# A change to a kernel

A Trainium2 kernel in raw Bass. Each change is traced through the code before it is run; then its result is given, and at the end why.

## The inputs

From the reference program:

~~~python
D_MODEL = 1024
BATCH = 1
SEQ = 512
DEPTH = 1
N_BRANCH = 4
MIX = D_MODEL // 4
ML_HEADS = 4
ML_DH = MIX // ML_HEADS
ML_CHUNK = 64
GLA_HEADS = 4
GLA_DH = MIX // GLA_HEADS
GLA_RANK = 16
GLA_TAU = 16.0
GLA_CHUNK = 16
CONF_WIDTH = 31
SC_WIDTH = 3
FFN_WIDTH = 3
FFN_HIDDEN = ((8 * D_MODEL // 3 + 255) // 256) * 256
EPS = 1e-6
IN_SPLITS = (
    ("ml_q", MIX), ("ml_k", MIX), ("ml_v", MIX), ("ml_o", MIX),
    ("ml_i", ML_HEADS), ("ml_f", ML_HEADS),
    ("gla_q", MIX), ("gla_k", MIX), ("gla_v", MIX), ("gla_r", MIX), ("gla_a", GLA_RANK),
    ("conf", 2 * MIX),
    ("sc", 3 * MIX),
    ("gate", N_BRANCH * D_MODEL),
)
IN_WIDTH = sum(w for _, w in IN_SPLITS)
POOL_WIDTH = D_MODEL // 2
POOL_GROUPS = 4
POOL_GROUP_DIM = POOL_WIDTH // POOL_GROUPS
POOL_WINDOWS = (2, 4, 8, 16)
N_HEADS = 8
HEAD_DIM = 64
ATTN_WIDTH = N_HEADS * HEAD_DIM
ROT_DIM = HEAD_DIM // 4
ROPE_THETA = 500000.0
IDX_HEADS = 8
IDX_DIM = 64
TOPK_MAX = 256
Q_BLOCK = 128
def setup_inputs(seed=0):
    out = dict(first_inputs(seed))
    for name, value in second_inputs(seed + 1).items():
        if name != "x":
            out[name + "_2"] = value
    return out
def setup_inputs(seed=0):
    import zlib
    import numpy as np
    out = dict(_drawn_inputs(seed))
    spreads = {}
    factors = {'tm_post_g': 3.066,
     'cm_post_g': 3.112,
     'ml_i_bias': 64.0,
     'ml_norm_g': 7.443,
     'gla_a_bias': 6.866,
     'gla_norm_g': 6.089,
     'conf_dw_b': 8.0,
     'conf_ln_g': 6.412,
     'conf_ln_b': 34.152,
     'conf_out_b': 25.09,
     'merge_gate_b': 8.0,
     'conv_b_2': 4.422,
     'norm_mix_g_2': 2.955,
     'norm_ffn_g_2': 3.384}
    for name, (base, spread) in spreads.items():
        noise = np.random.default_rng([zlib.crc32(name.encode()), seed]).standard_normal(out[name].shape)
        drawn = base * np.exp(spread * noise) if base else spread * noise
        out[name] = __import__('jax').numpy.asarray(drawn.astype(out[name].dtype))
    for name, factor in factors.items():
        out[name] = (out[name] * factor).astype(out[name].dtype)
    return out
~~~

## The kernel

This version passes the check below. Parts that the changes do not touch are left out, as marked.

~~~python
import numpy as np
import concourse.bass as bass
from concourse import mybir
from contextlib import ExitStack
FP32 = mybir.dt.float32
F32R = mybir.dt.float32r
U32 = mybir.dt.uint32
ALU = mybir.AluOpType
ACT = mybir.ActivationFunctionType
AX = mybir.AxisListType
P = 128
D = 1024
S = 512
KT = D // P
TT = S // P
MIX = D // 4
MT = MIX // P
HD = 64
# ... lines 19 to 24 left out
FT = FF // P
# ... lines 26 to 31 left out
UNIT = 2048
ADA_SUMMED = (KT, 4, 6, 6)
# ... lines 34 to 66 left out
    def put(name, a):
        at, n = CONST_AT[name]
        at += 2 * S if name in ("rope_cos", "rope_sin") else 0
        out[:a.shape[0], at:at + n] = a
# ... lines 71 to 95 left out
        self.bank, self.n, self.full = bank, n, None
# ... lines 97 to 100 left out
        self.order = []
# ... lines 102 to 119 left out
def program(nc, A, out):
    ctx = ExitStack()
    with ctx:
# ... lines 123 to 125 left out
        def sem(name):
            if name not in sems:
                sems[name] = ctx.enter_context(nc.semaphore(name))
            return sems[name]
        raw = [sb(f"w_raw{i}", [P, UNIT]) for i in range(2)]
        w_hi = [sb(f"w_hi{i}", [P, UNIT], F32R) for i in range(2)]
        w_lo = [sb(f"w_lo{i}", [P, UNIT], F32R) for i in range(2)]
        x = sb("x", [P, KT, S])
        h_hi = sb("h_hi", [P, KT, S], F32R)
        h_lo = sb("h_lo", [P, KT, S], F32R)
        y_hi = sb("y_hi", [P, 4, S], F32R)
        y_lo = sb("y_lo", [P, 4, S], F32R)
# ... lines 138 to 141 left out
        sq = sb("sq", [P, 2, S])
        rstd = sb("rstd", [P, S])
        tbuf = sb("tbuf", [P, 2, S])
# ... lines 145 to 148 left out
        work = sb("work", [P, WORK])
        bank = [ctx.enter_context(nc.psum_tensor(f"bank{b}", [P, 512], FP32)) for b in range(8)]
        def area(at, *shape):
            n = int(np.prod(shape))
            assert at + n <= WORK, (at, n)
            v = work[:, at:at + n]
            if len(shape) == 2:
                v = v.rearrange("p (a b) -> p a b", a=shape[0])
            if len(shape) == 3:
                v = v.rearrange("p (a b c) -> p a b c", a=shape[0], b=shape[1])
            return v
# ... lines 160 to 233 left out
        loaded = [sem("w_loaded0"), sem("w_loaded1"), sem("down_in2"), sem("down_in3")]
        hi_done = sem("w_hi_done")
        parted = [sem("w_parted0"), sem("w_parted1")]
        w_used = sem("w_used")
        full = [sem(f"bank_full{b}") for b in range(8)]
# ... lines 239 to 244 left out
        def wait_free(pe, t, i=0):
            if t.n > 1:
                pe.wait_ge(read[t.bank], t.n - 1 + i)
        def done(ins, t):
            ins.then_inc(t.full[0], 1)
        def release(ins, t):
            ins.then_inc(read[t.bank], 1)
        class Chain:
            def __init__(self, eng, name):
                self.eng, self.sem, self.n = eng, sem(name), 0
            def tick(self, ins):
                ins.then_inc(self.sem, 1)
                self.n += 1
# ... lines 258 to 280 stand in the diff
        def stage(j):
            return area(FT * S + 10 * S + j % 2 * S, S)
        def pair_of(j):
# ... lines 284 to 303 stand in the diff
        PAIRS = TT * NH2 // 2
# ... lines 305 to 319 left out
        tiles, T = Tiles(), {}
# ... lines 321 to 409 left out
        for name, per, step in [(n, 2, 1) for n in ("sc", "conf", "ml", "gla", "gate0", "gate1", "gate2", "gate3", "q", "k",
                                                    "v", "iq", "gp", "ga", "wo2")] + \
                [("up1", 2, 2), ("up2", 2, 2), ("ifa", 1, 1), ("ikw", 1, 1), ("yp", 4, 1), ("ya", 4, 1)] + \
                [(f"y{b}", 8, 1) for b in range(4)]:
# ... lines 414 to 422 stand in the diff
        for k, t in enumerate(T["ss2"] + T["ss4"] + T["ss5"]):
            t.full = (sem("ss_done"), k + 1, 0)
        for qt in range(TT):
            T["o"][qt].full = (sem("at_pv"), (qt + 1) * NH2, 0)
        for j in range(4):
            T["ada0"][j].full = (sem("ada_turned"), 2 * j + 2, 0)
        T["ada1"][0].full = (sem("ada_turned"), 20, 0)
        T["ada2"][0].full = (sem("ada_turned"), 24, 0)
# ... lines 431 to 433 left out
        def _(sp):
# ... lines 435 to 437 left out
            def put(u, dst, src):
                sp.dma_start(dst, src).then_inc(loaded[place(u)], 16)
# ... lines 440 to 522 left out
            column_units("gate1", w, C_GATE + D)
            row_unit(U["y1"], A["w_gla_out"][0], 0)
            for k in range(4):
# ... lines 526 to 533 stand in the diff
                    if g < 2:
                        before(u)
                    elif g == 3:
                        sp.wait_ge(sem("hid"), FT + 1)
# ... lines 538 to 548 stand in the diff
                    for hh in range(2):
                        rows = X[hh * HD + half * 8:hh * HD + half * 8 + 8]
# ... lines 551 to 559 left out
            def rotary_out(name, X, last):
                wait_read(sp, last)
# ... lines 562 to 618 left out
            def lo(u):
                pool.wait_ge(hi_done, u + 1)
                pool.tensor_tensor(w_lo[u % 2][:, :], raw[u % 2][:, :], w_hi[u % 2][:, :].bitcast(FP32), ALU.subtract)\
                    .then_inc(parted[u % 2], 1)
# ... lines 623 to 698 left out
        def _(act):
            ch = Chain(act, "act_step")
            vector_load(act, 0)
# ... lines 702 to 710 stand in the diff
                act.preload_act_table_set("natural_log_exp_and_others")
# ... lines 712 to 716 left out
            def norm_hi(shift=None, cs=range(KT)):
                for c in cs:
# ... lines 719 to 721 left out
                    act.activation(h_hi[:, c, :], tbuf[:, c % 2, :], ACT.Identity, bias=b).then_inc(sem("h_hi"), 1)
            def y_split(src, k, n):
                act.wait_ge(sem("y_src"), n)
                act.activation(y_hi[:, k, :], src, ACT.Copy).then_inc(sem("y_hi"), 1)
# ... lines 726 to 734 left out
                    act.wait_ge(sem("y_lo"), 8)
# ... lines 736 to 767 left out
                    act.activation(h_hi[:, c, :], bank[t.bank][:, :], ACT.Identity, **kw).then_inc(sem("h_hi"), 1)
                    act.wait_ge(sem("h_hi"), hn[0])
# ... lines 770 to 860 left out
                act.activation(y_hi[:, 2 + c, :], cf_acc[:, c, :], ACT.Copy).then_inc(sem("y_hi"), 1)
# ... lines 862 to 878 left out
            act.wait_ge(sem("y_lo"), 6)
# ... lines 880 to 939 left out
                    act.activation(h_hi[:, c, :], merged[:, c, :], ACT.Copy).then_inc(sem("h_hi"), 1)
# ... lines 941 to 945 left out
            def row_square(name, n):
                t = T[name][n]
                wait_full(act, t)
                act.activation(sq[:, n % 2, :], bank[t.bank][:, :], ACT.Square, accum_out=y_sums[:, n:n + 1]).then_inc(sem("rows_sq"), 1)
            def row_factor(name, tt):
                r = y_factor[:, tt:tt + 1]
                act.wait_ge(sem("rows_summed"), ROWS_BEFORE[name] + tt + 1)
                ch.link(act.activation(r, r, ACT.Ln, scale=1.0 / D, bias=eps))
                act.activation(r, r, ACT.Exp, scale=-0.5).then_inc(sem("rows_rms"), 1)
            def row_scaled(name, tt):
                t = T[name][2 * tt]
                act.wait_ge(sem("rows_rms"), ROWS_BEFORE[name] + tt + 1)
                release(act.activation(rows_of(name)[:, tt, 0:S], bank[t.bank][:, :], ACT.Copy, scale=y_factor[:, tt:tt + 1]), t)
            def rows(name, tt):
                row_square(name, 2 * tt)
                row_square(name, 2 * tt + 1)
                row_factor(name, tt)
# ... lines 963 to 974 left out
                    act.activation(h_hi[:, c, half_of(b)], h_t[:, c % 2, :], ACT.Identity, bias=mod[:, 3 * KT + c:3 * KT + c + 1])                       .then_inc(sem("h_hi"), 1)
# ... lines 976 to 980 left out
                    act.activation(h_hi[:, c, half_of(b)], h_t[:, 2 + c % 2, :], ACT.Identity, **kw).then_inc(sem("h_hi"), 1)
# ... lines 982 to 1015 left out
            ffn_hi_of_pair(1, (5,))
# ... lines 1017 to 1022 stand in the diff
                def part_hi(d, i=0):
                    act.wait_ge(sem("hid"), 2 * d + 3 + BEFORE[n] * (FT + 1) + i * 2)
                    if d >= 2:
                        act.wait_ge(w_used, down + d - 1 + i)
                    k = 2 * (d % 2)
                    act.activation(y_hi[:, k:k + 2, :].rearrange("p a b -> p (a b)"), work[:, bass.ds(i * (2 * S) + d * 2 * S, 2 * S)],
                                   ACT.Copy).then_inc(sem("down_hi" + n), 1)
                def up_units(i, last=False, begun=False):
                    if begun:
                        split(up + 2)
                    for k in range(2):
                        if last and k and n == "1":
                            down_hi(0)
# ... lines 1036 to 1042 stand in the diff
                            if deferred:
                                wait_read(act, t, i)
                                src = scaled[:, k, part, :]
# ... lines 1046 to 1048 left out
                            at = COLUMN[taps[2]] + part * FT + k
                            kw = {}
                            if bias:
# ... lines 1052 to 1110 stand in the diff
                part_hi(2)
                with act.Fori(0, 4) as i:
                    for d in (2, 3):
                        split(down + d + 1, i * 2, 2)
                        part_hi(d + 1, i * 2)
# ... lines 1116 to 1122 stand in the diff
                    act.activation(h_hi[:, c, half_of(b)], x[:, c, half_of(b)], ACT.Identity, scale=col("norm_mix_g_2", c))\
                       .then_inc(sem("h_hi"), 1)
# ... lines 1125 to 1145 stand in the diff
            split(U["iq"])
# ... lines 1147 to 1156 left out
            act.activation(gl_low[0:NH2, 0:S], bank[t.bank][HD:HD + NH2, :], ACT.Copy, scale=float(NH2) ** -0.5).then_inc(sem("iw_rows"), 1)
# ... lines 1158 to 1218 left out
                    .then_inc(sem("y_hi"), 1)
# ... lines 1220 to 1286 left out
        def _(pe):
# ... lines 1288 to 1522 left out
                pe.wait_ge(sem("y_lo"), n)
# ... lines 1524 to 1625 left out
            def rows_turned(name, res, b, ns=range(4)):
                for i in ns:
                    if i == ns[0]:
                        for n in range(4 * b, 4 * b + 4):
                            wait_read(pe, T[name][n])
                    t = T[res][4 * b + i]
                    wait_free(pe, t)
                    for c in (2 * i, 2 * i + 1):
                        for m in range(2):
                            at = (c % 2) * HALF + m * P
                            mm = pe.transpose(bank[t.bank][:, at:at + P], rows_of(name)[:, 2 * b + m, c * P:(c + 1) * P], ident)
                    done(mm, t)
# ... lines 1638 to 1663 left out
            def ffn(n, behind=None):
                up, down = U["up" + n], U["down" + n]
                def up_part(b, m, ks):
                    weights_ready(up + m)
                    for k in ks:
                        pe.wait_ge(sem("h_ready"), hseen[0] + KT * b + k + 1)
                        for part in range(2):
# ... lines 1671 to 1673 left out
                            hi, lo = (y_hi, y_lo) if m else (w_hi[up % 2], w_lo[up % 2])
# ... lines 1675 to 1700 left out
                def down_unit(d, i=0, first=False, last=False, behind=None):
# ... lines 1702 to 1707 left out
                    for c, t in enumerate(T["down" + n]):
# ... lines 1709 to 1720 left out
                        if last:
                            done(mm, t)
                        if behind:
# ... lines 1724 to 1770 stand in the diff
                with pe.Fori(0, 4) as i:
                    for d in (2, 3):
# ... lines 1773 to 1779 stand in the diff
                if k == 0:
                    wait_free(pe, t)
                for n in range(2):
                    mm = three(bank[t.bank][:, half_of(n)], u, k * 256 + n * P, P, h_hi[:, k, half_of(b)], h_lo[:, k, half_of(b)],
                               k == 0 and n == 0, k == KT - 1, True)
# ... lines 1785 to 1800 stand in the diff
                        pool_part(1, k, m)
# ... lines 1802 to 1849 left out
                        pe.wait_ge(sem("y_lo"), 8 + POOL_G)
# ... lines 1851 to 1901 left out
            pe.wait_ge(sem("y_lo"), 8 + POOL_G + TT)
# ... lines 1903 to 1922 left out
        def _(dve):
            ch = Chain(dve, "dve_step")
            def lo(u, i=0):
                dve.wait_ge(hi_done, u + 1 + i)
                dve.tensor_tensor(w_lo[u % 2][:, :], raw[u % 2][:, :], w_hi[u % 2][:, :].bitcast(FP32), ALU.subtract)\
                   .then_inc(parted[u % 2], 1)
# ... lines 1929 to 1940 left out
                        dve.wait_ge(sem("h_hi"), hn[0])
# ... lines 1942 to 1946 left out
                dve.wait_ge(sem("y_hi"), n)
                dve.tensor_tensor(y_lo[:, k, :], src, y_hi[:, k, :].bitcast(FP32), ALU.subtract).then_inc(sem("y_lo"), 1)
# ... lines 1949 to 1982 left out
                dve.wait_ge(sem("h_hi"), hn[0])
# ... lines 1984 to 2164 left out
            def product(c):
                return rstd[:, :] if c % 3 == 2 else tbuf[:, c % 3, :]
# ... lines 2167 to 2172 left out
                dve.wait_ge(sem("h_hi"), hn[0])
# ... lines 2174 to 2184 left out
                        dve.wait_ge(sem("y_lo"), 4)
# ... lines 2186 to 2328 left out
            def row_sum(name, tt):
                dve.wait_ge(sem("rows_sq"), 2 * (ROWS_BEFORE[name] + tt) + 2)
                dve.tensor_tensor(y_factor[:, tt:tt + 1], y_sums[:, 2 * tt:2 * tt + 1], y_sums[:, 2 * tt + 1:2 * tt + 2], ALU.add)\
                   .then_inc(sem("rows_summed"), 1)
            def row_scaled(name, tt, halves=(0, 1)):
                dve.wait_ge(sem("rows_rms"), ROWS_BEFORE[name] + tt + 1)
                for half in halves:
                    t = T[name][2 * tt + half]
                    release(dve.tensor_scalar(rows_of(name)[:, tt, half * S:(half + 1) * S], bank[t.bank][:, :], y_factor[:, tt:tt + 1], None, ALU.mult), t)
            def x_gained(res, k, b, c):
                i, m = divmod(c, 2)
                t = T[res][4 * b + i]
                wait_full(dve, t)
                dve.scalar_tensor_tensor(out=x[:, c, half_of(b)], in0=bank[t.bank][:, m * HALF:(m + 1) * HALF], scalar=gain[:, k, c:c + 1],
                                         in1=x[:, c, half_of(b)], op0=ALU.mult, op1=ALU.add).then_inc(sem("x_ready"), 1)
                if m:
                    dve.wait_ge(sem("x_ready"), k * KT + KT * b + c + 1)
                    dve.nop().then_inc(read[t.bank], 1)
# ... lines 2347 to 2365 left out
                dve.wait_ge(sem("h_hi"), hn[0] + KT * b + HI_ORDER[b].index(c + 1) + 1)
# ... lines 2367 to 2370 left out
                dve.wait_ge(sem("h_hi"), hn[0] + KT * b + HI_ORDER[b].index(c) + 1)
# ... lines 2372 to 2414 left out
            ffn_t(1, 7)
# ... lines 2416 to 2421 stand in the diff
                def part_lo(d, i=0):
                    dve.wait_ge(sem("down_hi" + n), d + 1 + i)
                    k = 2 * (d % 2)
                    flat = lambda a: a[:, k:k + 2, :].rearrange("p a b -> p (a b)")
                    dve.tensor_tensor(flat(y_lo), work[:, bass.ds(i * (2 * S) + d * 2 * S, 2 * S)], flat(y_hi).bitcast(FP32),
                                      ALU.subtract).then_inc(sem("down_lo" + n), 1)
                def up_units(i, last=False, begun=False, sums=0):
                    if begun:
# ... lines 2430 to 2443 stand in the diff
                            part_lo(k)
                        if deferred:
                            for part in range(2):
# ... lines 2447 to 2449 left out
                        for tap in (1, 0):
                            for part in range(2):
                                t, c = T["up" + n][2 * k + part], cbuf[:, k, part, :]
                                src = scaled[:, k, part, :] if deferred else bank[t.bank][:, :]
                                if tap:
                                    dve.wait_ge(sem("center"), i * 4 + (BEFORE[n] * 2 * FT + 2 * k + part + 1))
                                else:
                                    dve.wait_ge(sem("tap"), i * 4 + (BEFORE[n] * 2 * FT + 2 * k + part + 1))
# ... lines 2458 to 2467 left out
                def down_sums(i, k):
# ... lines 2469 to 2473 left out
                    dve.wait_ge(made, i * 6 + (3 * k - 5))
# ... lines 2475 to 2481 stand in the diff
                        dve.wait_ge(sem("down_lo1"), 2 * j - 2)
# ... lines 2483 to 2523 stand in the diff
                    wait_read(dve, T["ada2"][0])
# ... lines 2525 to 2531 left out
                else:
                    with dve.Fori(1, PAIR - 1) as i:
# ... lines 2534 to 2558 stand in the diff
                part_lo(2)
# ... lines 2560 to 2566 left out
            def low_part(c, gains, tok=slice(0, S)):
                hn[0] += 1
                dve.wait_ge(sem("h_hi"), hn[0])
                dve.scalar_tensor_tensor(out=h_lo[:, c, tok], in0=x[:, c, tok], scalar=gains[:, c:c + 1], in1=h_hi[:, c, tok].bitcast(FP32),
# ... lines 2571 to 2597 stand in the diff
                    mixed_low(1, c - 1)
            mixed_low(1, KT - 1)
            dve.wait_ge(sem("x_sq"), KT)
            flat = lambda a: a.rearrange("p a b -> p (a b)")
# ... lines 2602 to 2632 left out
                dve.wait_ge(sem("y_hi"), 8 + g + 1)
                ins = dve.scalar_tensor_tensor(out=y_lo[:, g, :], in0=bank[t.bank][:, :], scalar=col("pool_scale_2", g),
                                               in1=y_hi[:, g, :].bitcast(FP32), op0=ALU.mult, op1=ALU.subtract)
                ins.then_inc(sem("y_lo"), 1)
                dve.wait_ge(sem("y_lo"), 8 + g + 1)
# ... lines 2638 to 2759 left out
                dve.wait_ge(sem("y_hi"), 8 + POOL_G + qt + 1)
                tok = slice(qt * P, (qt + 1) * P)
                dve.tensor_tensor(y_lo[:, :, tok], bank[t.bank][:, :].rearrange("p (a b) -> p a b", a=4), y_hi[:, :, tok].bitcast(FP32),
                                  ALU.subtract).then_inc(sem("y_lo"), 1)
                dve.wait_ge(sem("y_lo"), 8 + POOL_G + qt + 1)
# ... lines 2765 to 2863 left out
~~~

## The check

Each version is built for the chip and then run in the instruction-level simulator with its race detector on. The run must end, and the outputs must be finite and agree with the reference within bounds. A version can fail by a data race, a semaphore race, a deadlock, NaN or inf, wrong values, a read of memory that it has not written, or a refusal by the build. The simulator fills memory that was never written with NaN and refuses most reads of bytes that still belong to an earlier tile.

## Change 1, to the kernel above

~~~diff
--- before.py
+++ after.py
@@ -258,23 +258,28 @@
                 return self.n
             def link(self, ins):
                 self.eng.wait_ge(self.sem, self.tick(ins))
+        PAIR = FT // 2
+        FIRST_OF = [(g,) for g in range(PAIR)]
+        SECOND_OF = [tuple(range(a, min(a + 2, PAIR))) for a in range(0, PAIR, 2)]
+        THIRD_OF = [tuple(range(a, min(a + 4, PAIR))) for a in range(0, PAIR, 4)]
+        PAIRS_OF = FIRST_OF + SECOND_OF + THIRD_OF
+        DOWN_UNITS, THIRD = len(PAIRS_OF), PAIR + len(SECOND_OF)
         U, unit = {}, 0
         for name, n in [("sc", 3), ("conf", 2), ("ifa", 1), ("ml", 4), ("gate3", 4), ("y3", 1), ("gla", 4),
                         ("gate2", 4), ("y2", 1), ("gate0", 4), ("y0", 1), ("gate1", 4), ("y1", 1),
-                        ("wo", 4), ("up1", FT), ("down1", FT),
+                        ("wo", 4), ("up1", FT), ("down1", DOWN_UNITS),
                         ("pool", 2), ("iq", 2), ("ikw", 1), ("q", 2), ("k", 2), ("v", 2), ("gp", 4), ("yp", 2),
                         ("ga", 4), ("ya", 2), ("wo2", 4), ("up2", FT), ("down2", FT // 2)]:
             U[name] = unit
             unit += n
         N_UNITS = unit
         IFA = U["ifa"]
-        PAIR = FT // 2
         BEFORE = {"1": 0, "2": 1}
         ROWS_BEFORE = {"wo": 0, "down1": TT}
         DOWN = U["down1"]
         def place(u):
             g = u - DOWN
-            return g % 4 if 0 <= g < FT else u % 2
+            return g % 4 if 0 <= g < DOWN_UNITS else u % 2
         def loaded_at(u):
             return sum(48 if v == IFA else 32 for v in range(u + 1) if place(v) == place(u))
         raw_at = [raw[0], raw[1], area(FT * S + 4 * S, UNIT), area(FT * S, UNIT)]
@@ -284,20 +289,23 @@
             return area(j * 2 * S, 2 * S)
         def parts_at(y, h, g):
             flat = lambda a: a.rearrange("p a b -> p (a b)")
-            if g < 2 or g >= FT - 2:
-                return flat(y[:, 2 * (g % 2):2 * (g % 2) + 2, :])
+            if g < 2 or g >= THIRD:
+                k = 2 * (g % 2 if g < 2 else (g - THIRD) % 2)
+                return flat(y[:, k:k + 2, :])
             k = 2 * ((g - 2) % 4)
             return flat(h[:, k:k + 2, :])
-        def down_weights(w, h, g):
-            if g == FT - 2:
-                return h[:, 4:8, :].rearrange("p a b -> p (a b)")
-            return w[(DOWN + g) % 2][:, :]
+        def down_size(g):
+            n = len(PAIRS_OF[g])
+            return (4 if g < PAIR else 2 * n if g < THIRD else n) * S
+        def inner(g):
+            p = PAIRS_OF[g]
+            pairs = area(p[0] * 2 * S, len(p), 2 * S)
+            return pairs[:, :, QUAD:3 * QUAD] if g < THIRD else pairs[:, :, 3 * QUAD:4 * QUAD]
         QUAD = S // 2
         FIRST = ((0, 0, 0), (2, 1, 5), (1, 2, 1), (3, 3, 4))
         kept = nc.dram_tensor("down_sums", (PAIR, P, 4 * S), FP32, kind="Internal").ap()
         def sum_slot(p):
             return area((18, 14)[p % 2] * S, 4 * S)
-        SECOND = ((1, 1, 0), (0, 2, 1), (2, 0, 4))
         CF_MEAN_AT, CF_VAR_AT, VALUES_AT = 3, 5, 4
         ML_STEPS = [(2 * pair, j) for pair in range(MH // 2) for j in range(TT)]
         GATE2_AFTER = {0: 0, 1: 1, 2: 2, 3: 3, 5: 5, 6: 6}
@@ -414,9 +422,10 @@
             for n in range(per - 1, len(T[name]), per):
                 T[name][n].full = (w_used, U[name] + (n + 1) // per, step)
         T["down2"][KT - 1].full = (w_used, U["down2"] + PAIR, 0)
-        T["down1"][KT - 2].full = (w_used, DOWN + FT, 0)
+        T["down1"][3].full = (w_used, DOWN + THIRD, 0)
+        T["down1"][KT - 2].full = (w_used, DOWN + DOWN_UNITS, 0)
         for m in range(2):
-            T["down1"][5 + 2 * m].full = (sem("mid"), 4 * m + 3, 0)
+            T["down1"][5 + 2 * m].full = (sem("mid"), 7 + 2 * m, 0)
         T["wo"][KT - 1].full = (w_used, U["wo"] + 4, 0)
         for m in range(2):
             T["pool"][2 + m].full = (w_used, U["pool"] + m + 1, 0)
@@ -526,8 +535,8 @@
                 row_unit(U["wo"] + k, A["w_o"][0], k * 2 * P)
             ffn_units("1", A["ffn_w_up"][0], A["ffn_w_down"][0])
             def down_rows(w_down):
-                for g in range(FT):
-                    u, dst, r = DOWN + g, raw_at[g % 4], g % PAIR * 2 * P
+                for g in range(DOWN_UNITS):
+                    u, dst, pairs = DOWN + g, raw_at[g % 4], PAIRS_OF[g]
                     if g == 0:
                         for k in range(2):
                             sp.wait_ge(sem(f"sums_kept{k}"), 16 * ((PAIR + 1 - k) // 2))
@@ -538,11 +547,19 @@
                     elif g > 3:
                         sp.wait_ge(parted[u % 2], u // 2 - 1)
                     if g < PAIR:
+                        r = g * 2 * P
                         put(u, dst[:, 0:S], w_down[r:r + P, 0:S])
                         put(u, dst[:, S:4 * S], kept[g][:, S:4 * S])
+                    elif g < THIRD:
+                        for q in range(2):
+                            n = len(pairs) * S
+                            p, c = divmod(q * n, D)
+                            r = (2 * (pairs[0] + p) + 1) * P
+                            put(u, dst[:, q * n:(q + 1) * n], w_down[r:r + P, c:c + n])
                     else:
-                        put(u, dst[:, 0:S], kept[g - PAIR][:, 0:S])
-                        put(u, dst[:, S:3 * S], w_down[r + P:r + 2 * P, :])
+                        for a, b in ((0, 2), (2, len(pairs))):
+                            put(u, dst[:, a * S:b * S].rearrange("p (a n) -> p a n", a=b - a),
+                                kept[pairs[0] + a:pairs[0] + b].rearrange("a p n -> p a n")[:, :, 0:S])
             down_rows(A["ffn_w_down"][0])
             def rows_between(name, X, gather):
                 for half in range(2):
@@ -702,9 +719,7 @@
             vector_load(act, 1)
             def split(u, i=0, units=0):
                 act.wait_ge(loaded[u % 2], loaded_at(u) + (i * 16 if units else 0))
-                if u == DOWN + FT:
-                    act.wait_ge(w_used, DOWN + FT - 3)
-                elif u >= 2:
+                if u >= 2:
                     act.wait_ge(w_used, u - 1 + i)
                 act.activation(w_hi[u % 2][:, :], raw[u % 2][:, :], ACT.Copy).then_inc(hi_done, 1)
             def log_and_exp():
@@ -1017,6 +1032,27 @@
             ffn_hi(1, (3,))
             ffn_hi(1, (6, 7))
             hn[0] += 2 * KT
+            def down_hi(g):
+                act.wait_ge(loaded[g % 4], loaded_at(DOWN + g))
+                act.wait_ge(w_used, DOWN + g - 1)
+                m = down_size(g)
+                act.activation(w_hi[(DOWN + g) % 2][:, 0:m], raw_at[g % 4][:, 0:m], ACT.Copy).then_inc(hi_done, 1)
+            def inner_hi(g):
+                if g < PAIR:
+                    act.wait_ge(sem("hid_td"), 2 * g + 2)
+                else:
+                    act.wait_ge(sem("down_lo1"), 2 * min(PAIRS_OF[g][-1] + 1, PAIR))
+                if g >= 2:
+                    act.wait_ge(w_used, DOWN + (2 if THIRD <= g < THIRD + 2 else g - 1 if g >= THIRD else max(g - 3, 0)))
+                dst = parts_at(y_hi, h_hi, g)
+                if g < PAIR:
+                    act.activation(dst[:, 0:S], pair_of(g)[:, 0:S], ACT.Copy)
+                    ins = act.activation(dst[:, S:2 * S], stage(g), ACT.Copy)
+                else:
+                    n, src = len(PAIRS_OF[g]), inner(g)
+                    size = n * (S if g < THIRD else QUAD)
+                    ins = act.activation(dst[:, 0:size].rearrange("p (a b) -> p a b", a=n), src, ACT.Copy)
+                ins.then_inc(sem("down_hi1"), 1)
             def ffn(n, taps, bias):
                 up, down = U["up" + n], U["down" + n]
                 deferred = n == "2"
@@ -1036,7 +1072,7 @@
                         elif not begun:
                             split(up + k + 1, i * 2, 2)
                         if last:
-                            (hidden_hi if n == "1" else part_hi)(k)
+                            (inner_hi if n == "1" else part_hi)(k)
                         act.wait_ge(sem("hid"), i * 2 + (BEFORE[n] * (FT + 1) + 1))
                         for part in range(2):
                             t = T["up" + n][2 * k + part]
@@ -1052,59 +1088,37 @@
                                 kw["bias"] = par[:, bass.ds(i * 2 + (COLUMN[bias] + part * FT + k), 1)]
                             act.activation(cbuf[:, k, part, :], src, ACT.Identity,
                                            scale=par[:, bass.ds(i * 2 + at, 1)], **kw).then_inc(sem("center"), 1)
+                        if last and k and n == "1":
+                            down_hi(1)
                         if deferred:
                             act.wait_ge(sem("conv2"), i * 4 + (2 * k + 1))
                         else:
                             wait_read(act, T["up" + n][2 * k], i)
                         act.activation(cbuf[:, k, 0, :], cbuf[:, k, 0, :], ACT.Silu).then_inc(sem("silu"), 1)
-                def down_hi(g):
-                    act.wait_ge(loaded[g % 4], loaded_at(DOWN + g))
-                    act.wait_ge(w_used, DOWN + (g - 2 if g == FT - 2 else g - 1))
-                    dst, src = down_weights(w_hi, h_hi, g), raw_at[g % 4]
-                    if g < PAIR:
-                        ins = act.activation(dst[:, :], src[:, :], ACT.Copy)
-                    else:
-                        ins = act.activation(dst[:, 0:3 * S], src[:, 0:3 * S], ACT.Copy)
-                    ins.then_inc(hi_done, 1)
-                def hidden_hi(g):
-                    j = g % PAIR
-                    if g < PAIR:
-                        act.wait_ge(sem("hid_td"), 2 * j + 2)
-                    else:
-                        act.wait_ge(sem("down_lo1"), 2 * j + 2)
-                    if g >= 2:
-                        act.wait_ge(w_used, DOWN + (2 if g >= FT - 2 else max(g - 3, 0)))
-                    dst, pair = parts_at(y_hi, h_hi, g), pair_of(j)
-                    if g < PAIR:
-                        act.activation(dst[:, 0:S], pair[:, 0:S], ACT.Copy)
-                        ins = act.activation(dst[:, S:2 * S], stage(j), ACT.Copy)
-                    else:
-                        ins = act.activation(dst[:, 0:3 * QUAD], pair[:, QUAD:4 * QUAD], ACT.Copy)
-                    ins.then_inc(sem("down_hi1"), 1)
-                def aside(m):
+                def aside(c, m):
                     if m:
                         act.wait_ge(w_used, DOWN + PAIR)
                     else:
                         act.wait_ge(sem("first_done"), 1)
-                    for c, dst in ((0, sq), (4, tbuf)):
-                        act.activation(dst[:, m, :], bank[T["down1"][c + 2 * m].bank][:, :], ACT.Copy).then_inc(sem("aside"), 1)
+                    dst = tbuf if c else sq
+                    act.activation(dst[:, m, :], bank[T["down1"][c + 2 * m].bank][:, :], ACT.Copy).then_inc(sem("aside"), 1)
                 up_units(0, begun=True)
                 with act.Fori(1, FT // 2 - 1) as i:
                     up_units(i)
                 up_units(FT // 2 - 1, last=True)
                 if n == "1":
-                    down_hi(1)
-                    hidden_hi(2)
-                    hidden_hi(3)
-                    for g in range(1, FT - 1):
+                    inner_hi(2)
+                    for g in range(1, THIRD):
+                        down_hi(g + 1)
+                        if g + 2 < DOWN_UNITS - 1:
+                            inner_hi(g + 2)
+                        if g == PAIR - 1:
+                            aside(0, 0)
+                            aside(0, 1)
                         if g == PAIR:
-                            aside(1)
-                        down_hi(g + 1)
-                        if g + 3 < FT:
-                            hidden_hi(g + 3)
-                        if g == PAIR - 1:
-                            aside(0)
-                    split(DOWN + FT)
+                            aside(4, 0)
+                            aside(4, 1)
+                            log_and_exp()
                     return
                 split(down + 1)
                 split(down + 2)
@@ -1116,7 +1130,6 @@
                 if down + FT // 2 < N_UNITS:
                     split(down + FT // 2)
             ffn("1", ("ffn_dw_w/0", "ffn_dw_w/1", "ffn_dw_w/2"), None)
-            log_and_exp()
             def mixed_hi(b, cs):
                 for c in cs:
                     act.wait_ge(sem("x_ready"), 3 * KT + KT * b + c + 1)
@@ -1125,21 +1138,31 @@
             def x_square(b, cs):
                 for c in cs:
                     act.activation(x_sq[:, c:c + 2, half_of(b)], x[:, c:c + 2, half_of(b)], ACT.Square).then_inc(sem("x_sq"), 1)
-            for tt in range(TT - 1):
-                rows("down1", tt)
-            row_square("down1", 2 * TT - 2)
-            act.wait_ge(w_used, DOWN + FT - 1)
-            mixed_hi(0, (0, 1, 2))
-            row_square("down1", 2 * TT - 1)
-            mixed_hi(0, (3,))
-            row_factor("down1", TT - 1)
-            row_scaled("down1", TT - 1)
+            act.wait_ge(sem("mid"), 10)
+            row_square("down1", 0)
+            row_square("down1", 1)
+            down_hi(THIRD + 1)
+            row_factor("down1", 0)
+            row_square("down1", 2)
+            row_square("down1", 3)
+            row_factor("down1", 1)
+            inner_hi(THIRD + 2)
+            down_hi(THIRD + 2)
+            mixed_hi(0, (0, 1, 2, 3))
+            split(U["pool"])
+            row_square("down1", 4)
+            row_square("down1", 5)
             mixed_hi(0, (4,))
+            row_factor("down1", 2)
+            row_square("down1", 6)
+            row_square("down1", 7)
+            mixed_hi(0, (5,))
+            row_factor("down1", 3)
+            row_scaled("down1", 3)
+            mixed_hi(0, (6,))
             split(U["pool"] + 1)
-            mixed_hi(0, (5,))
-            x_square(0, (0, 2))
-            mixed_hi(0, (6, 7))
-            x_square(0, (4, 6))
+            mixed_hi(0, (7,))
+            x_square(0, (0, 2, 4, 6))
             for c in range(0, KT, 2):
                 mixed_hi(1, (c, c + 1))
                 x_square(1, (c,))
@@ -1724,47 +1747,59 @@
                             behind(c)
                     if not last:
                         mm.then_inc(w_used, 1)
-                def product(g, m, kinds):
-                    whole = g < PAIR
-                    w_h, w_l = down_weights(w_hi, h_hi, g), down_weights(w_lo, h_lo, g)
-                    p_h, p_l = parts_at(y_hi, h_hi, g), parts_at(y_lo, h_lo, g)
-                    for part, weight, c in kinds:
-                        t = T["down1"][c + 2 * m]
-                        if g == 0:
-                            wait_free(pe, t)
-                        if g == PAIR:
-                            pe.wait_ge(*{0: (sem("aside"), 2 * m + 1), 1: (sem("mid"), 4 * m + 3), 4: (sem("mid"), 4 * m + 4)}[c])
-                        a, b = part * QUAD + m * P, weight * S
-                        hi, lo = p_h[:, a:a + P], p_l[:, a:a + P]
-                        pe.matmul(bank[t.bank][:, :], hi, w_h[:, b:b + S], start=g == 0, stop=False, skip_group_check=True)
-                        pe.matmul(bank[t.bank][:, :], lo, w_h[:, b:b + S], start=False, stop=False, skip_group_check=True)
-                        mm = pe.matmul(bank[t.bank][:, :], hi, w_l[:, b:b + S], start=False, stop=not whole, skip_group_check=True)
-                        if g == FT - 1:
-                            done(mm, t)
-                    return mm
+                def product(g, m, part, weight, c):
+                    t = T["down1"][c + 2 * m]
+                    hi, lo = (parts_at(y, h, g)[:, part * QUAD + m * P:part * QUAD + (m + 1) * P] for y, h in ((y_hi, h_hi), (y_lo, h_lo)))
+                    w_h, w_l = (w[(DOWN + g) % 2][:, weight * S:(weight + 1) * S] for w in (w_hi, w_lo))
+                    pe.matmul(bank[t.bank][:, :], hi, w_h, start=g == 0, stop=False, skip_group_check=True)
+                    pe.matmul(bank[t.bank][:, :], lo, w_h, start=False, stop=False, skip_group_check=True)
+                    return pe.matmul(bank[t.bank][:, :], hi, w_l, start=False, stop=g >= PAIR, skip_group_check=True)
                 def down_ready(g):
                     weights_ready(DOWN + g)
                     pe.wait_ge(sem("down_lo1"), 2 * g + 1 if g < PAIR else PAIR + g + 1)
+                def first_products(g):
+                    for m in range(2):
+                        for q in ((0, 1, 2, 3), (1, 3, 0, 2))[m]:
+                            part, weight, c = FIRST[q]
+                            if g == 0:
+                                wait_free(pe, T["down1"][c + 2 * m])
+                            mm = product(g, m, part, weight, c)
+                        if g == PAIR - 1 and m == 0:
+                            mm.then_inc(sem("first_done"), 1)
+                    mm.then_inc(w_used, 1)
+                def second_products(g, order):
+                    for c, m in order:
+                        t = T["down1"][c + 2 * m]
+                        if g == PAIR:
+                            pe.wait_ge(*((sem("mid"), 3 * m + 3) if c else (sem("aside"), m + 1)))
+                        for q in range(len(PAIRS_OF[g])):
+                            mm = product(g, m, 2 * q + (1 - c), 2 * q + c, c)
+                        if g == THIRD - 1 and (c, m) != order[-1]:
+                            done(mm, t)
+                    mm.then_inc(w_used, 1)
+                def third_products(g, m):
+                    t = T["down1"][4 + 2 * m]
+                    if g == THIRD:
+                        pe.wait_ge(sem("mid"), 8 + 2 * m)
+                    for q in range(len(PAIRS_OF[g])):
+                        mm = product(g, m, q, q, 4)
+                    if g == DOWN_UNITS - 1 and m == 0:
+                        done(mm, t)
+                    if m:
+                        mm.then_inc(w_used, 1)
                 if n == "1":
-                    for g in range(FT - 2):
+                    for g in range(PAIR):
                         down_ready(g)
-                        mm = product(g, 0, FIRST if g < PAIR else SECOND)
-                        if g == PAIR - 1:
-                            mm.then_inc(sem("first_done"), 1)
-                        mm = product(g, 1, FIRST if g < PAIR else SECOND)
-                        mm.then_inc(w_used, 1)
-                    a, b = FT - 2, FT - 1
-                    c11, c21, c12 = SECOND
-                    down_ready(a)
-                    product(a, 0, (c11, c21))
-                    product(a, 1, (c11, c21))
-                    product(a, 0, (c12,))
-                    down_ready(b)
-                    product(b, 0, (c11, c21))
-                    product(b, 1, (c11, c21))
-                    product(b, 0, (c12,))
-                    product(a, 1, (c12,)).then_inc(w_used, 1)
-                    product(b, 1, (c12,))
+                        first_products(g)
+                    for g in range(PAIR, THIRD):
+                        down_ready(g)
+                        second_products(g, ((0, 0), (0, 1), (1, 0), (1, 1)) if g < THIRD - 1 else ((0, 0), (1, 0), (0, 1), (1, 1)))
+                    for g in range(THIRD, DOWN_UNITS):
+                        down_ready(g)
+                        third_products(g, 0)
+                        if g == DOWN_UNITS - 2:
+                            rows_turned("down1", "res", 0)
+                        third_products(g, 1)
                     return
                 down_unit(0, first=True)
                 down_unit(1)
@@ -1773,7 +1808,6 @@
                         down_unit(d, i)
                 down_unit(10, last=True, behind=behind)
             ffn("1")
-            rows_turned("down1", "res", 0)
             def pool_part(b, k, m):
                 u, t = U["pool"] + m, T["pool"][2 * b + m]
                 pe.wait_ge(sem("h_ready"), hseen[0] + KT * b + k + 1)
@@ -1785,16 +1819,14 @@
                 if k == KT - 1:
                     done(mm, t)
             weights_ready(U["pool"])
-            for k in range(4):
+            for k in range(6):
                 pool_part(0, k, 0)
             rows_turned("down1", "res", 1)
-            pool_part(0, 4, 0)
+            for k in range(6, KT):
+                pool_part(0, k, 0)
             weights_ready(U["pool"] + 1)
-            for k in range(5):
+            for k in range(KT):
                 pool_part(0, k, 1)
-            for k in range(5, KT):
-                for m in range(2):
-                    pool_part(0, k, m)
             for ks in (range(4), range(4, KT)):
                 for m in range(2):
                     for k in ks:
@@ -2416,6 +2448,27 @@
             ffn_lo(1, 6)
             ffn_lo(1, 7)
             hn[0] += 2 * KT
+            def down_low(g):
+                u, m = DOWN + g, down_size(g)
+                dve.wait_ge(hi_done, u + 1)
+                dve.tensor_tensor(w_lo[u % 2][:, 0:m], raw_at[g % 4][:, 0:m], w_hi[u % 2][:, 0:m].bitcast(FP32),
+                                  ALU.subtract).then_inc(parted[u % 2], 1)
+            def inner_lo(g):
+                dve.wait_ge(sem("down_hi1"), g + 1)
+                hi, low = parts_at(y_hi, h_hi, g), parts_at(y_lo, h_lo, g)
+                if g < PAIR:
+                    dve.tensor_tensor(low[:, 0:S], pair_of(g)[:, 0:S], hi[:, 0:S].bitcast(FP32), ALU.subtract)
+                    dve.tensor_tensor(low[:, S:2 * S], stage(g), hi[:, S:2 * S].bitcast(FP32), ALU.subtract).then_inc(sem("down_lo1"), 1)
+                    inner_fourth(g)
+                else:
+                    n, src = len(PAIRS_OF[g]), inner(g)
+                    size = n * (S if g < THIRD else QUAD)
+                    hi, low = (a[:, 0:size].rearrange("p (a b) -> p a b", a=n) for a in (hi, low))
+                    dve.tensor_tensor(low, src, hi.bitcast(FP32), ALU.subtract).then_inc(sem("down_lo1"), 1)
+            def inner_fourth(j):
+                pair, e = pair_of(j), stage(j)
+                dve.wait_ge(sem("down_lo1"), 2 * j + 1)
+                dve.tensor_tensor(pair[:, QUAD:2 * QUAD], pair[:, 2 * QUAD:3 * QUAD], e[:, 0:QUAD], ALU.subtract).then_inc(sem("down_lo1"), 1)
             def ffn(n, taps):
                 up, down = U["up" + n], U["down" + n]
                 deferred = n == "2"
@@ -2430,14 +2483,15 @@
                         lo(up + 2)
                     for k in range(2):
                         if last and k and n == "1":
-                            hidden_lo(1)
+                            inner_lo(1)
                             down_low(0)
+                            inner_sums(2)
                         elif not begun:
                             lo(up + k + 1, i * 2)
                             if last and n == "1":
-                                hidden_sums(0)
-                                hidden_sums(1)
-                                hidden_lo(0)
+                                inner_sums(0)
+                                inner_sums(1)
+                                inner_lo(0)
                         if sums and k < sums:
                             down_sums(i, k)
                         if last and n == "2":
@@ -2475,7 +2529,7 @@
                     dve.tensor_tensor(blocks[:, 0:3:2, :], blocks[:, 0:3:2, :], a11, ALU.add).then_inc(made, 1)
                     dve.wait_ge(made, i * 6 + (3 * k - 4))
                     dve.tensor_tensor(blocks[:, 0:2, :], blocks[:, 0:2, :], x1, ALU.add).then_inc(made, 1)
-                def hidden_sums(j):
+                def inner_sums(j):
                     pair, e = pair_of(j), stage(j)
                     dve.wait_ge(sem("hid_e"), j + 1)
                     if j >= 2:
@@ -2483,41 +2537,22 @@
                     dve.tensor_tensor(e[:, 0:QUAD], pair[:, 0:QUAD], pair[:, QUAD:2 * QUAD], ALU.subtract).then_inc(sem("hid_td"), 1)
                     dve.wait_ge(sem("hid_td"), 2 * j + 1)
                     dve.tensor_tensor(e[:, QUAD:2 * QUAD], e[:, 0:QUAD], pair[:, 3 * QUAD:4 * QUAD], ALU.subtract).then_inc(sem("hid_td"), 1)
-                def hidden_fourth(j):
-                    pair, e = pair_of(j), stage(j)
-                    dve.wait_ge(sem("down_lo1"), 2 * j + 1)
-                    dve.tensor_tensor(pair[:, QUAD:2 * QUAD], pair[:, 2 * QUAD:3 * QUAD], e[:, 0:QUAD], ALU.subtract).then_inc(sem("down_lo1"), 1)
-                def down_low(g):
-                    u, src = DOWN + g, raw_at[g % 4]
-                    hi, low = down_weights(w_hi, h_hi, g), down_weights(w_lo, h_lo, g)
-                    dve.wait_ge(hi_done, u + 1)
-                    if g < PAIR:
-                        ins = dve.tensor_tensor(low[:, :], src[:, :], hi[:, :].bitcast(FP32), ALU.subtract)
-                    else:
-                        ins = dve.tensor_tensor(low[:, 0:3 * S], src[:, 0:3 * S], hi[:, 0:3 * S].bitcast(FP32), ALU.subtract)
-                    ins.then_inc(parted[u % 2], 1)
-                def hidden_lo(g):
-                    dve.wait_ge(sem("down_hi1"), g + 1)
-                    hi, low, pair = parts_at(y_hi, h_hi, g), parts_at(y_lo, h_lo, g), pair_of(g % PAIR)
-                    if g < PAIR:
-                        dve.tensor_tensor(low[:, 0:S], pair[:, 0:S], hi[:, 0:S].bitcast(FP32), ALU.subtract)
-                        ins = dve.tensor_tensor(low[:, S:2 * S], stage(g), hi[:, S:2 * S].bitcast(FP32), ALU.subtract)
-                    else:
-                        ins = dve.tensor_tensor(low[:, 0:3 * QUAD], pair[:, QUAD:4 * QUAD], hi[:, 0:3 * QUAD].bitcast(FP32), ALU.subtract)
-                    ins.then_inc(sem("down_lo1"), 1)
-                    if g < PAIR:
-                        hidden_fourth(g)
-                def between(m):
-                    mid, p1, p5 = sem("mid"), sq[:, m, :], tbuf[:, m, :]
-                    c21, c12, c22 = (bank[T["down1"][c + 2 * m].bank][:, :] for c in (1, 4, 5))
-                    dve.wait_ge(sem("aside"), 2 * m + 1)
+                def third_corner(m):
+                    mid, p1 = sem("mid"), sq[:, m, :]
+                    c21, c22 = (bank[T["down1"][c + 2 * m].bank][:, :] for c in (1, 5))
+                    dve.wait_ge(sem("aside"), m + 1)
                     dve.tensor_tensor(p1, c22, p1, ALU.subtract).then_inc(mid, 1)
-                    dve.wait_ge(mid, 4 * m + 1)
+                    dve.wait_ge(mid, 3 * m + 1)
+                    dve.tensor_tensor(c22, c21, p1, ALU.add).then_inc(mid, 1)
+                    dve.wait_ge(mid, 3 * m + 2)
                     dve.tensor_tensor(c21, c21, p1, ALU.add).then_inc(mid, 1)
-                    dve.wait_ge(sem("aside"), 2 * m + 2)
-                    dve.wait_ge(mid, 4 * m + 2)
-                    dve.tensor_tensor(c22, c21, p5, ALU.subtract).then_inc(mid, 1)
-                    dve.tensor_tensor(c12, p5, p1, ALU.subtract).then_inc(mid, 1)
+                def other_corners(m):
+                    mid, u2, p5 = sem("mid"), sq[:, m, :], tbuf[:, m, :]
+                    c12, c22 = (bank[T["down1"][c + 2 * m].bank][:, :] for c in (4, 5))
+                    dve.wait_ge(sem("aside"), m + 3)
+                    dve.wait_ge(mid, 6)
+                    dve.tensor_tensor(c22, c22, p5, ALU.subtract).then_inc(mid, 1)
+                    dve.tensor_tensor(c12, p5, u2, ALU.subtract).then_inc(mid, 1)
                 up_units(0, begun=True)
                 if n == "1":
                     ada_out(T["ada2"][0], 5 * KT, KT)
@@ -2534,25 +2569,22 @@
                         up_units(i)
                 up_units(FT // 2 - 1, last=True)
                 if n == "1":
-                    hidden_sums(2)
-                    hidden_sums(3)
                     down_low(1)
-                    hidden_lo(2)
-                    hidden_sums(4)
-                    hidden_lo(3)
-                    for g in range(1, FT - 1):
-                        if g == PAIR:
-                            between(1)
+                    inner_lo(2)
+                    inner_sums(3)
+                    for g in range(1, THIRD):
                         down_low(g + 1)
                         if g == PAIR - 1:
-                            between(0)
-                        if g + 4 < PAIR:
-                            hidden_sums(g + 4)
+                            third_corner(0)
+                        if g + 3 < PAIR:
+                            inner_sums(g + 3)
+                        if g + 2 < DOWN_UNITS - 1:
+                            inner_lo(g + 2)
+                        if g == PAIR - 1:
+                            third_corner(1)
                         if g == PAIR:
-                            hidden_lo(g + 2)
-                        if g != PAIR - 1 and g + 3 < FT:
-                            hidden_lo(g + 3)
-                    lo(DOWN + FT)
+                            other_corners(0)
+                            other_corners(1)
                     return
                 lo(down + 1)
                 lo(down + 2)
@@ -2571,27 +2603,36 @@
                                          op0=ALU.mult, op1=ALU.subtract).then_inc(sem("h_ready"), 1)
             def mixed_low(b, c):
                 low_part(c, col("norm_mix_g_2", 0, KT), half_of(b))
-            for tt in range(TT - 1):
-                row_sum("down1", tt)
-                row_scaled("down1", tt)
+            row_sum("down1", 0)
+            down_low(THIRD + 1)
+            row_sum("down1", 1)
+            u = DOWN + THIRD + 1
+            dve.wait_ge(parted[u % 2], u // 2 + 1)
+            row_scaled("down1", 0)
+            row_scaled("down1", 1)
+            inner_lo(THIRD + 2)
             x_gained("res", 3, 0, 0)
             x_gained("res", 3, 0, 1)
+            down_low(THIRD + 2)
             mixed_low(0, 0)
             x_gained("res", 3, 0, 2)
             mixed_low(0, 1)
-            x_gained("res", 3, 0, 3)
+            for c in (3, 4, 5):
+                x_gained("res", 3, 0, c)
+            lo(U["pool"])
             mixed_low(0, 2)
-            row_sum("down1", TT - 1)
             mixed_low(0, 3)
-            x_gained("res", 3, 0, 4)
-            row_scaled("down1", TT - 1, (1,))
-            x_gained("res", 3, 0, 5)
+            row_sum("down1", 2)
             mixed_low(0, 4)
+            row_scaled("down1", 2)
+            mixed_low(0, 5)
+            row_sum("down1", 3)
+            x_gained("res", 3, 0, 6)
+            x_gained("res", 3, 0, 7)
+            row_scaled("down1", 3, (1,))
+            mixed_low(0, 6)
             lo(U["pool"] + 1)
-            for c in range(6, KT):
-                x_gained("res", 3, 0, c)
-                mixed_low(0, c - 1)
-            mixed_low(0, KT - 1)
+            mixed_low(0, 7)
             for c in range(KT):
                 x_gained("res", 3, 1, c)
                 if c:
~~~

### Trace

1. Hunks, with FF = 2816, FT = 22, PAIR = 11, S = 512, QUAD = 256.
- Units: `PAIRS_OF` holds 11 + 6 + 3 groups, so DOWN_UNITS = 20 and THIRD = 17. DOWN = 34 + 4 + 22 = 60. `place` changes.
- `parts_at`, `down_size`, `inner` replace `down_weights`; `SECOND` goes.
- `full` of down1 tiles 3, 6 (`w_used`) and 5, 7 (`mid`).
- SP `down_rows`: three load shapes.
- ACT `split` loses its special case; `down_hi`, `inner_hi`, `aside`, the loop and the tail are rewritten.
- PE: first, second and third products, `rows_turned`, pool order.
- DVE: `down_low`, `inner_lo`, `third_corner`, `other_corners`, loop and tail.

2. Load shapes. For g = 11, n = 1024: q = 0 gives (p, c) = (0, 0), row 128, and q = 1 gives (1, 0), row 384. For g = 16 (pair 10), n = 512: c = 0 and 512, row 21·128; `down_size` is 1024 and both pieces are loaded. For g = 19, pairs (8, 9, 10): slices (0,2) and (2,3), 1536 columns, equal to `down_size`. Every unit has two `put`s, matching 32 in `loaded_at`. Unit 80 has place 0, and `split` uses `loaded[0]`.

3. Operand indices. Second products: c = 0 takes part 2q+1 and weight 2q; c = 1 takes part 2q and weight 2q+1. `inner` gives quads 1, 2 of each pair, so c = 1 uses the fourth with columns 512.., and c = 0 uses quad 2 with columns 0... The old `SECOND` had (1,1,0) and (0,2,1) over quads 1..3 with the weight at S:3S: the same pairing. Third products take quad 3 with `kept[:, 0:S]`, as the old (2,0,4).

4. Corner algebra. Old: u2 = c22 − p1, c21 += u2, c22 = c21 − p5, c12 = p5 − u2. New: c22 = c21 + u2, c21 += u2, c22 −= p5, c12 = p5 − u2. The results are equal. `tensor_tensor(c22, c21, p1)` has one PSUM input and a 4-byte PSUM output, which is legal. `mid` runs 1..3, 4..6, 7, 8, 9, 10; tiles 5, 7 are full at 7, 9; PE waits 3, 6 for c = 1 and 8, 10 for tiles 4, 6. At 7, DVE still works on c12, but in tile 4's bank, not tile 5's.

5. Do two engines meet in one bank at `aside`? `aside(0,0)` waits `first_done`, set after all m = 0 products of g = 10; `aside(0,1)` waits `w_used` 71. `third_corner(m)` waits `aside` m+1 and touches tiles 1+2m, 5+2m; PE writes tile 2m after the same count. `aside(4,m)` reads tiles 4, 6, and DVE writes them only after `aside` m+3. The banks stay apart.

6. `down_lo1` counts: 2 per g < 11, then 1 each, so `inner_lo(g)` gives 12 + g = `PAIR + g + 1`. `inner_hi(11)` waits 2·2 = 4 for the fourth of pairs 0, 1; `inner_hi(16)` waits 22, given by `inner_fourth(10)` at DVE trip 8. The wait of 22 is passed by one in-order producer.

7. Parts slots. For g in 6..16 the h slot (g−2)%4 was last read by unit g−4, done at `w_used` DOWN+g−3, which is the wait; for g in 2..5 it was last read by the up phase, done at DOWN, and the wait is DOWN + max(g−3, 0). g = 17, 18 use y slots 0, 1 after DOWN+2. g = 19 reuses slot 0 after DOWN+18, the end of unit 17. `mixed_hi(0, 0..3)` overwrites columns 0..3 of `h_hi`, last read by units 14 and 15; it follows `down_hi(19)`, which waits DOWN+18. In the DVE tail `mixed_low` follows `h_hi`.

8. Order of issue. ACT: `down_hi` 0, 1, then 2..17 in the loop, 18, 19 in the tail, `split(80)`, `split(81)`: `hi_done` stays in unit order. `inner_hi` runs 0..18, then 19. `down_hi(g+1)` waits DOWN+g, the end of unit g−1, the last reader of that weight slot. The moved `down_hi(1)` waits DOWN, the end of the last up unit, which needs `lo` of that unit, issued at DVE k = 0, and `down_hi(0)` already waited DOWN−1. PE's bank waits there are left out. `inner_sums(2)` waits `hid_e` 3 and `down_lo1` 2, given by `inner_lo(0)` earlier; it rewrites `stage(0)`, read by `inner_hi(0)` before that.

9. Trip g = 10 and 11 for a cycle. ACT: `down_hi(11)`, `inner_hi(12)` (DOWN+9), `aside(0,·)`. DVE: `down_low(11)`, `third_corner(0)`, `inner_lo(12)`, `third_corner(1)`. PE unit 10 needs only earlier work. At g = 11 `down_hi(12)` waits DOWN+11, `aside(4,·)` follows, DVE finishes `mid` 10 without PE. No cycle forms.

10. Does `row_square("down1", 0)` overwrite `sq` while DVE reads u2? `act.wait_ge(sem("mid"), 10)` closes it. Tile `full`: unit 16 in order (0,0), (1,0), (0,1), (1,1) gives `done` to tiles 0, 1, 2, and tile 3 uses `w_used` DOWN+17. Tile 4 gets `done`, tile 6 uses DOWN+20.

11. Tail for a cycle. PE unit 18 needs `down_hi(18)`, after squares 0, 1 (unit 16) and DOWN+17. `rows_turned(0)` needs releases of tiles 0..3 by DVE `row_scaled` 0, 1, which need `row_factor` 0, 1; both precede `inner_hi(19)` on ACT. `inner_hi(19)` waits unit 17 only. DVE: `inner_lo(19)`, `x_gained` 0, 1 after the turn, `down_low(19)` after `down_hi(19)`. `mixed_hi(0,3)` needs `x_gained` 3, which follows `mixed_low(0,1)` only. `split(80)` waits 79, the end of unit 18. Squares 4..7 need unit 19. PE pool k = 0..5 needs `mixed_low(0,5)`, which precedes `row_sum(3)` and needs `mixed_hi(5)`, after squares 6, 7. `rows_turned(1)` then needs `row_scaled(3)` on both engines, neither behind PE. `split(81)` waits 80. The chain completes.

12. Does writing `rows_of("down1")` early hit live data in `work`? DVE writes rows 0, 1 while units 18, 19 are pending. `parted[0] >= 78//2 + 1 = 40` is reached by `down_low(18)` (even units 0..78 number 40, the Pool share left out), which ends reads of `raw_at[2]`; ACT's read precedes through `hi_done`. `raw_at[3]` holds unit 19 and pairs 8..10 are read later by `inner_hi(19)`, `inner_lo(19)`. Rows 2, 3 come after `inner_lo(19)` and `down_low(19)` with waits between. The address in `rows_of` is left out, as are the banks of `T["res"]`, which must avoid tiles 4..7 while those accumulate.

13. Loads and neighbours. SP unit g > 3 waits `parted` u//2 − 1, which is unit u−4, the same raw slot. Unit 80 into `raw[0]` follows unit 76; its wait lies in `before`, left out. `tbuf` and `sq` reuse by `aside` comes after the up phase. ACT `row_scaled(3)` on tile 6 waits `rows_rms`, after square 6; DVE reads tile 7 after the same count.

14. No printed line gives a certain fault. The riskiest new access is the early DVE write of rows 0, 1 into `work`, closed against unit 18's raw buffer by `dve.wait_ge(parted[u % 2], u // 2 + 1)`. A race through the unseen placements remains possible. The version should pass.

Verdict before the run: it passes the check (chance of passing: 66 in 100).

### Result

The version passed the check. It also gave the right result on a Trainium2 chip.

## Why change 1 passed

A near version failed with a data race:

~~~text
RaceCondition: Single-core race (core 0)
WRITE(work) without proper synchronization with prior op READ(work) which is DVE instruction #764, but this WRITE is only synchronized with DVE instructions through #763.
Prior Instruction I-10548 : DVE TensorTensor wait:S[w_hi_done]>=79 out=[dt.float32r@w_lo0_set:[[2048, 128], [1, 2048]]] in=[dt.float32@work_set+13312:[[17936, 128], [1, 2048]], dt.float32@w_hi0_set:[[2048, 128], [1, 2048]]] op=AluOpType.subtract  update:S[w_parted0]++1
[cut]
~~~

From that version to this one:

~~~diff
--- before.py
+++ after.py
@@ -2607,4 +2607,6 @@
             down_low(THIRD + 1)
             row_sum("down1", 1)
+            u = DOWN + THIRD + 1
+            dve.wait_ge(parted[u % 2], u // 2 + 1)
             row_scaled("down1", 0)
             row_scaled("down1", 1)
~~~

The tightest place is the DVE tail, where `row_scaled("down1", 0)` and `row_scaled("down1", 1)` now write `rows_of("down1")` into `work` while later down units are still pending. Unit DOWN + THIRD + 1 = 78 (g = 18) is staged in `raw_at[2]`, `area(FT * S + 4 * S, UNIT)`, which starts at 26·512 = 13312. That is the prior read in the message: `work_set+13312`, `S[w_hi_done]>=79`, output `w_lo0`, update `w_parted0`, which is `down_low(THIRD + 1)`. The writer's line is cut; it is likely the DVE `row_scaled`, since the only difference is the wait placed before it.

The rule that the message shows: on DVE a later write does not count as ordered after an earlier read by issue order alone; it takes a wait or an explicit drain, and the near version's write was synchronized with DVE through #763, one short of #764. `dve.wait_ge(parted[u % 2], u // 2 + 1)` waits for `parted[0]` to reach 40, the increment attached to that read, so the raw buffer has been consumed before the rows land. The Trainium skill's page "VectorE: DVE Perf Modes" measures stale data for a read after a write on one engine without a semaphore; it does not say the same of a write after a read. The near version on a chip: not run.

The trace in hindsight. The forecast was right. Step 12 decided it, and step 14 ranked it first: `parted[0] >= 40` from `down_low(18)` ends the reads of `raw_at[2]`, the read the near version's message names. Step 12 rested on the left-out address of `rows_of` and the banks of `T["res"]`, step 8 on PE's left-out bank waits, step 13 on the left-out `before`. The pass in the simulator and the right result on the chip settle those doubts for this run; the message also shows a write in `work` overlapping `raw_at[2]`.

To carry over. When a reordering moves a write into a shared scratch area earlier, list every buffer aliased onto those bytes and find a wait or an explicit drain that orders the write after its last reader, also when that reader is an earlier instruction on the same engine.
